# A change to a kernel

A Trainium2 kernel in Tile. Each change is traced through the code before it is run; then its result is given, and at the end why.

## The inputs

From the reference program:

~~~python
D_MODEL = 1024
BATCH = 1
SEQ = 512
DEPTH = 1
CHUNK = 64
EPS = 1e-6
D_MIX = D_MODEL
D_A = D_MIX // 2
A_HEADS = 4
A_HEAD_DIM = D_A // A_HEADS
GMLP_BLOCK = 128
D_B = D_MIX - D_A
B_HEADS = 4
B_KEY_DIM = D_B // B_HEADS
B_VAL_DIM = D_B // B_HEADS
D_BK = B_HEADS * B_KEY_DIM
D_BV = B_HEADS * B_VAL_DIM
D_IN = 2 * D_A + 2 * D_BK + 2 * D_BV
N_GROUPS = 4
EXPERTS_PER_GROUP = 8
N_EXPERTS = N_GROUPS * EXPERTS_PER_GROUP
TOP_K_IN_GROUP = 2
D_EXPERT = D_MODEL // 2
MOE_BLOCK = 256
DEPTH_2 = 2
N_MIXERS = 4
CONV_WIDTH = 3
CONV_DIM = D_MODEL
DIL_WINDOWS = (128, 512, 2048)
DIL_RATES = (1, 4, 16)
DIL_HEADS = 8
DIL_HEAD_DIM = D_MODEL // DIL_HEADS
DIL_DIM = DIL_HEADS * DIL_HEAD_DIM
SWA_HALF = 128
SWA_Q_HEADS = 16
SWA_KV_HEADS = 4
SWA_HEAD_DIM = 64
SWA_DIM = SWA_Q_HEADS * SWA_HEAD_DIM
DIFF_HEADS = 8
DIFF_HEAD_DIM = D_MODEL // (2 * DIFF_HEADS)
DIFF_DIM = DIFF_HEADS * 2 * DIFF_HEAD_DIM
Q_BLOCK = 128
ROPE_THETA = 10000.0
NORM_EPS = 1e-6
SUBLN_EPS = 1e-5
def setup_inputs(seed=0):
    out = dict(first_inputs(seed))
    for name, value in second_inputs(seed + 1).items():
        if name != "x":
            out[name + "_2"] = value
    return out
def setup_inputs(seed=0):
    import zlib
    import numpy as np
    out = dict(_drawn_inputs(seed))
    spreads = {}
    factors = {'gmlp_v_gain': 2.936,
     'hgrn_lower_bounds': 4.022,
     'b_group_router': 6.424,
     'b_expert_router': 3.454,
     'norm_g_2': 5.666,
     'final_g_2': 2.822}
    for name, (base, spread) in spreads.items():
        noise = np.random.default_rng([zlib.crc32(name.encode()), seed]).standard_normal(out[name].shape)
        drawn = base * np.exp(spread * noise) if base else spread * noise
        out[name] = __import__('jax').numpy.asarray(drawn.astype(out[name].dtype))
    for name, factor in factors.items():
        out[name] = (out[name] * factor).astype(out[name].dtype)
    return out
~~~

## The kernel

This version passes the check below. Parts that the changes do not touch are left out, as marked.

~~~python
from collections import deque
from functools import partial
from contextlib import ExitStack
import concourse.bass as bass
import concourse.tile as tile
from concourse import mybir
from concourse._compat import with_exitstack
F32 = mybir.dt.float32
F32R = mybir.dt.float32r
BF = mybir.dt.bfloat16
I32 = mybir.dt.int32
AF = mybir.ActivationFunctionType
OP = mybir.AluOpType
AX = mybir.AxisListType
PSUM = bass.MemoryType.PSUM
S, D = 512, 1024
KT = D // 128
NT = S // 128
NE, NG, EPG = 32, 4, 8
CAP = 64
NEXTRA = 8
NPAIR = NE // 2
HEADS = 8
EPS = 1e-6
BIG = 1.0e6
NEG = -1.0e30
SLOTS = 21
# ... lines 28 to 36 left out
):
    nc = tc.nc
    V, A, P, T = nc.vector, nc.scalar, nc.gpsimd, nc.tensor
    dbg = dbg or {}
    cp = ctx.enter_context(tc.tile_pool(name="const", bufs=1))
    wp = ctx.enter_context(tc.tile_pool(name="big", bufs=SLOTS))
    sp = ctx.enter_context(tc.tile_pool(name="small", bufs=2))
    pp = ctx.enter_context(tc.tile_pool(name="psum", bufs=8, space=PSUM))
    ctx.enter_context(tc.manual_schedule())
    live = [0]
    def W(shape, dt=F32, name="w"):
        live[0] += 1
        return wp.tile(shape, dt, tag="w", name=name)
    def free(*ts):
        live[0] -= len(ts)
    def bank(shape=(128, 512), name="ps"):
        return pp.tile(list(shape), F32, tag="b", name=name)
    def mm(o, l, r, start, stop):
        T.matmul(o, l, r, start=start, stop=stop)
    specs = []
    loaded, parts, wlive = {}, {}, [0]
    at = {"load": 0, "split": 0, "taken": 0, "reserve": 2, "ahead": 2, "depth": 2, "most": SLOTS}
    def want(src, shape, cut=True):
        specs.append((src, shape, cut))
        return len(specs) - 1
    def emit_load():
        j = at["load"]
        src, shape, _ = specs[j]
        loaded[j] = W(shape, name="ld")
        wlive[0] += 0 if specs[j][2] else 1
        nc.sync.dma_start(loaded[j], src)
        at["load"] = j + 1
    def emit_split(cuts=1):
        j = at["split"]
        while at["load"] <= j:
            emit_load()
        _, shape, cut = specs[j]
        at["split"] = j + 1
        if cut:
            raw = loaded.pop(j)
            hi = W(shape, F32R, name="hi")
            lo = W(shape, F32R, name="lo")
            parts[j] = (hi, lo)
            n = shape[1] // cuts
            for a in range(cuts):
                r = slice(a * n, (a + 1) * n)
                A.activation(hi[:, r], raw[:, r], AF.Copy)
                V.tensor_tensor(lo[:, r], raw[:, r], hi[:, r].bitcast(F32), op=OP.subtract)
                if a == cuts - 1:
                    free(raw)
                yield
    def pump():
        while (at["load"] < len(specs) and at["load"] - at["split"] < at["depth"]
               and live[0] < SLOTS - at["reserve"] and wlive[0] < at["most"]):
            emit_load()
    def presplit():
        j = at["split"]
        if j < at["load"] and j < at["taken"] + at["ahead"] and live[0] < SLOTS - 1 and specs[j][2]:
            for _ in emit_split():
                pass
    def get(j):
        while at["split"] <= j:
            for _ in emit_split():
                pass
        at["taken"] = j + 1
        return parts.pop(j) if specs[j][2] else loaded.pop(j)
    side, back = deque(), deque()
    def step(queue):
        while queue:
            try:
                next(queue[0])
                return
            except StopIteration:
                queue.popleft()
    def drain(queue=side):
        while queue:
            step(queue)
    def feat_spec(src, c0):
        return want(src[:, c0:c0 + 256].rearrange("(k p) f -> p k f", p=128), [128, 8, 256])
    def tok_spec(src, c0, order=(0, 1)):
        return [want(src[a * 512:(a + 1) * 512, c0:c0 + 512].rearrange("(k p) f -> p k f", p=128),
                     [128, 4, 512]) for a in order]
    xr = x[0].rearrange("(t p) d -> p t d", p=128)
    h = cp.tile([128, NT, D], F32, name="h")
# ... lines 121 to 129 left out
    for t in range(NT):
        nc.sync.dma_start(h[:, t, :], xr[:, t, :])
        if t == 0:
            nc.sync.dma_start(g1[:, 0, :], norm1_gain[0:1, :].to_broadcast([128, D]))
            emit_load()
    ident = cp.tile([128, 128], F32, name="ident")
    ones = cp.tile([128, 128], F32, name="ones")
    jp = cp.tile([128, 128], F32, name="jp")
    P.iota(jp, pattern=[[1, 128]], base=0, channel_multiplier=-1, allow_small_or_imprecise_dtypes=True)
    V.tensor_scalar(ident, jp, 0.0, None, op0=OP.is_equal)
    mhalf = cp.tile([128, 8], F32, name="mhalf")
    V.memset(mhalf, -0.5)
    def rstd(out, ss, n, eps, w):
        P.tensor_scalar(out, ss, 1.0 / n, eps, op0=OP.mult, op1=OP.add)
        P.tensor_tensor(out, out, mhalf[:, :w], op=OP.pow)
    class Split:
        def __init__(self):
            self.t = {}
        def quad(self, a):
            if a not in self.t:
                self.t[a] = [W([128, 4, 512], F32R, name=n) for n in ("ah", "al")]
            return self.t[a]
        def __getitem__(self, k):
            hi, lo = self.quad(k // 4)
            return hi[:, k % 4, :], lo[:, k % 4, :]
        def free(self):
            for t in self.t.values():
                free(*t)
    def sumsq(t, src, out, junk):
        if t % 4 == 2:
            V.scalar_tensor_tensor(junk[:, 1, :], src, 1.0, src, op0=OP.mult, op1=OP.mult, accum_out=out)
        else:
            A.activation(junk[:, 0, :], src, AF.Square, accum_out=out)
    def turn_split(dst, half, t, src):
        pt = bank()
        c = slice(t * 128, (t + 1) * 128)
        for k in range(4):
            T.transpose(pt[:, k * 128:(k + 1) * 128], src[:, k * 128:(k + 1) * 128], ident)
        p3 = pt.rearrange("p (k s) -> p k s", k=4)
        hi, lo = dst.quad(half)
        A.activation(hi[:, :, c], p3, AF.Copy)
        V.tensor_tensor(lo[:, :, c], p3, hi[:, :, c].bitcast(F32), op=OP.subtract)
    LB, NB2, BS, NGC, BM, CK, CC = 0, 8, 16, 20, 36, 84, 108
    NROW = 116
    rows = cp.tile([NROW, 128], F32, name="rows")
    cols = cp.tile([128, NROW], F32, name="cols")
    ph = ExitStack()
    hp_ = ph.enter_context(tc.tile_pool(name="phase1", bufs=1))
    smask = hp_.tile([128, 512], F32, name="smask")
    cm_f = hp_.tile([128, 128], F32, name="cm_f")
    cmask = hp_.tile([128, 128], I32, name="cmask")
    sv = hp_.tile([128, 4, 2, 4], F32, name="sv")
    so = hp_.tile([128, 4, 4, 2], F32, name="so")
    dec = hp_.tile([128, 4, 8], F32, name="dec")
    lbt = hp_.tile([128, 6, 4], F32, name="lbt")
    lb, oml = lbt[:, 0, :], lbt[:, 1, :]
    RUN = 6
    def run_group(ps, terms, first=True, last=True):
        terms = list(terms)
        for n, (l, r) in enumerate(terms):
            mm(ps, l, r, first and n == 0, last and n == len(terms) - 1)
            if n % RUN == RUN - 1:
                yield
    def passes(pairs):
        for lh, ll, rh, rl in pairs:
            yield lh, rh
            yield lh, rl
            yield ll, rh
    def feat_job(j, act, evac, m0):
        hi, lo = get(j)
        for m in range(2):
            ps = bank()
            c = slice(m * 128, (m + 1) * 128)
            yield from run_group(ps, passes(
                (hi[:, k, c], lo[:, k, c], *act[k]) for k in range(KT)))
            evac(m0 + m, ps)
        free(hi, lo)
    def half_pass(ps, w, act, t, a, first, last):
        c = slice(t * 128, (t + 1) * 128)
        return run_group(ps, passes(
            (act[4 * a + k][0][:, c], act[4 * a + k][1][:, c], w[0][:, k, :], w[1][:, k, :])
            for k in range(4)), first, last)
    def tok_job(js, act, evac, order=(0, 1)):
        ps = {}
        for n, a in enumerate(order):
            w = get(js[n])
            for t in range(NT):
                if n == 0:
                    ps[t] = bank()
                yield from half_pass(ps[t], w, act, t, a, n == 0, n == 1)
                if n == 1:
                    evac(t, ps[t])
            free(*w)
    def tile_job(js, act, evac, order=(0, 1)):
        wts = [get(j) for j in js]
        for t in range(NT):
            ps = bank()
            for n, a in enumerate(order):
                yield from half_pass(ps, wts[n], act, t, a, n == 0, n == 1)
            evac(t, ps)
        free(*[b for w in wts for b in w])
    def drive(gen, every=2, back_every=2):
        n = 0
        for _ in gen:
            n += 1
            pump()
            presplit()
            if n % every == 0:
                step(side)
            if n % back_every == 0:
                step(back)
    mods = {}
    def mod_task(l, eng):
        acc = W([128, 2, D], name="acc")
        m = cp.tile([128, 24], F32, name=f"mod{l}")
        wms = deque()
        todo = [(part, n) for part in range(3) for n in range(4)]
        def load(part, n):
            wm = W([128, 2, D], name="wm")
            eng.dma_start(wm, w_mod_2[l, n * 256:(n + 1) * 256, part * D:(part + 1) * D]
                          .rearrange("(k p) f -> p k f", p=128))
            wms.append(wm)
        load(*todo[0])
        for i, (part, n) in enumerate(todo):
            if i + 1 < len(todo):
                load(*todo[i + 1])
            yield
            wm = wms.popleft()
            dst = acc[:, part % 2, :]
            for k in range(2):
                s = cs[:, 2 * n + k:2 * n + k + 1]
                if n + k == 0:
                    V.tensor_scalar(dst, wm[:, k, :], s, None, op0=OP.mult)
                else:
                    V.scalar_tensor_tensor(dst, wm[:, k, :], s, dst, op0=OP.mult, op1=OP.add)
                yield
            free(wm)
            if n == 3:
                for _ in range(3):
                    yield
                pc = bank()
                for j in range(8):
                    mm(pc[:, j:j + 1], dst[:, j * 128:(j + 1) * 128], ones[:, 0:1], True, True)
                b = BM + 24 * l + 8 * part
                V.tensor_tensor(m[:, 8 * part:8 * part + 8], pc[:, :8], cols[:, b:b + 8], op=OP.add)
                yield
        V.scalar_tensor_tensor(m[:, 8:16], m[:, 8:16], 1.0, cols[:, NGC + 8 * l:NGC + 8 * l + 8],
# ... lines 277 to 280 left out
    def gate_rows(l, gb):
        for a in range(2):
            pt = bank()
            for k in range(4):
                T.transpose(pt[:, k * 128:(k + 1) * 128], mods[l][2][:, 4 * a + k:4 * a + k + 1].to_broadcast([128, 128]), ident)
            A.activation(gb[:, a * 512:(a + 1) * 512], pt, AF.Copy)
    cs = cp.tile([128, 8], F32, name="cs")
    xs = [W([128, 2, D], name="xs") for _ in range(2)]
    junk = W([128, 2, D], name="junk")
    ss1 = cp.tile([128, 8], F32, name="ss1")
    nT = Split()
    def norm1(t):
        x_t = xs[t // 2][:, t % 2, :]
        sumsq(t, h[:, t, :], ss1[:, t:t + 1], junk)
        rstd(ss1[:, 4 + t:5 + t], ss1[:, t:t + 1], D, EPS, 1)
        V.scalar_tensor_tensor(x_t, h[:, t, :], ss1[:, 4 + t:5 + t], g1[:, 0, :], op0=OP.mult, op1=OP.mult)
    def turn1(t):
        for half in range(2):
            turn_split(nT, half, t, xs[t // 2][:, t % 2, half * 512:(half + 1) * 512])
# ... lines 300 to 310 left out
    wsT = rowg[:, 3, :].rearrange("p (g j) -> p g j", g=4)
    nc.sync.dma_start(rowg[:, 0, :], gmlp_v_gain[0:1, :].to_broadcast([128, 512]))
    nc.sync.dma_start(rowg[:, 1, :], hgrn_out_gain[0:1, :].to_broadcast([128, 512]))
    nc.sync.dma_start(ws, gmlp_w_s[0].rearrange("g i j -> i g j"))
# ... lines 315 to 332 left out
        pc = bank()
# ... lines 334 to 337 left out
        V.tensor_scalar(cm_f, jp, 0.0, None, op0=OP.is_ge)
# ... lines 339 to 358 left out
    IV = W([128, 4, 512], name="iv")
    def ev_i(t, ps):
        A.activation(IV[:, t, :], ps, AF.Copy)
# ... lines 362 to 364 left out
    HA, HB = {}, {}
    HO = W([128, 4, 512], name="ho")
    def ev_f(m, ps):
        F, K = HA[m // 2][:, m % 2, :], HA[m // 2][:, 2 + m % 2, :]
        A.activation(F, ps, AF.Sigmoid)
        V.tensor_scalar(F, F, oml[:, m:m + 1], lb[:, m:m + 1], op0=OP.mult, op1=OP.add)
        V.tensor_scalar(K, F, -1.0, 1.0, op0=OP.mult, op1=OP.add)
    def ev_q(m, ps):
        Q = HB[m // 2][:, m % 2, :]
        A.activation(Q, ps, AF.Sigmoid)
        V.tensor_tensor(Q, ps, Q, op=OP.mult)
    def ch(ap):
        return ap.rearrange("p (c s) -> p c s", s=64)
    hgrn_done = []
    def hgrn(a):
# ... lines 380 to 405 left out
        SC, KDT = ([hd[:, i + l, :] for l in range(2)] for i in (0, 2))
        ST = W([128, 2, 8, 128], name="st")
# ... lines 408 to 439 left out
        for l in range(2):
# ... lines 441 to 444 left out
            for n4 in range(4):
# ... lines 446 to 451 left out
                for n in range(max(2 * n4, 1), 2 * n4 + 2):
                    b = n % 2
                    mm(po[64 * b:64 * b + 64, c], B[l][:, n * 64:(n + 1) * 64], st[:, n, :], False, True)
            po3 = po.rearrange("p (t e) -> p t e", e=128)
            sq = sp.tile([128, 512], F32, name="sq", tag="sq")
            A.activation(sq, po, AF.Square)
            V.tensor_reduce(so[:, m, :, 0], sq.rearrange("p (t e) -> p t e", e=128), axis=AX.X, op=OP.add)
            rstd(so[:, m, :, 1], so[:, m, :, 0], 128, EPS, 4)
            V.tensor_tensor(HO[:, :, e], po3, so[:, m, :, 1:2].to_broadcast([128, 4, 128]), op=OP.mult)
            yield
        free(hb, hd, ST)
# ... lines 463 to 469 left out
    GV = W([128, 4, 512], name="gv")
    def ev_v(t, ps):
        gv = GV[:, t, :]
        A.activation(gv, ps, AF.Gelu)
        sq = sp.tile([128, 512], F32, name="sq", tag="sq")
        A.activation(sq, gv, AF.Square)
        V.tensor_reduce(sv[:, t, 0, :], sq.rearrange("p (g e) -> p g e", e=128), axis=AX.X, op=OP.add)
        rstd(sv[:, t, 1, :], sv[:, t, 0, :], 128, EPS, 4)
        g3 = gv.rearrange("p (g e) -> p g e", e=128)
        V.tensor_tensor(g3, g3, sv[:, t, 1, :, None].to_broadcast([128, 4, 128]), op=OP.mult)
        V.tensor_tensor(gv, gv, rowg[:, 0, :], op=OP.mult)
    drive(tok_job(j_v, nT, ev_v), every=1)
    MX = W([128, 4, 512], name="mx")
    def gmlp_mix():
        for n in range(4):
            pm = bank()
            for g in range(4):
                c = slice(g * 128, (g + 1) * 128)
                mm(pm[:, c], wsT[:, g, :], GV[:, n, c], True, True)
            V.tensor_tensor(MX[:, n, :].rearrange("p (g e) -> p g e", e=128),
                            pm.rearrange("p (g e) -> p g e", e=128),
                            cols[:, BS:BS + 4, None].to_broadcast([128, 4, 128]), op=OP.add)
            yield
        free(GV)
    side.append(gmlp_mix())
    cT = Split()
    def ev_g(t, ps):
        while len(hgrn_done) < 2:
            step(side)
        sg = sp.tile([128, 512], F32, name="sg", tag="sg")
        A.activation(sg, ps, AF.Sigmoid)
        V.tensor_tensor(sg, sg, ps, op=OP.mult)
        V.tensor_tensor(sg, sg, rowg[:, 1, :], op=OP.mult)
        V.tensor_tensor(HO[:, t, :], HO[:, t, :], sg, op=OP.mult)
    drive(tok_job(j_g, nT, ev_g))
    free(IV)
    def cat_b():
        yield
        yield
        for t in range(NT):
            turn_split(cT, 1, t, HO[:, t, :])
            yield
        free(HO)
    side.append(cat_b())
    def cat_a(t):
        yield
        turn_split(cT, 0, t, MX[:, t, :])
        yield
    def ev_u(t, ps):
        gu = sp.tile([128, 512], F32, name="gu", tag="sg")
        A.activation(gu, ps, AF.Gelu)
        V.tensor_tensor(MX[:, t, :], MX[:, t, :], gu, op=OP.mult)
        side.append(cat_a(t))
    drive(tok_job(j_u, nT, ev_u), every=1)
    nT.free()
    free(rowg)
    jg, ju, jd = {}, {}, {}
    for p in range(NPAIR):
        for d, w in ((jg, w_gate), (ju, w_up)):
            for a in range(2):
                for e in (2 * p, 2 * p + 1):
                    d[e, a] = want(w[0, e, a * 512:(a + 1) * 512, :].rearrange("(k q) f -> q k f", q=128),
                                   [128, 4, 512], False)
        for a in range(2):
            for e in (2 * p, 2 * p + 1):
                jd[e, a] = want(w_down[0, e, :, a * 512:(a + 1) * 512].rearrange("(k q) f -> q k f", q=128),
                                [128, 4, 512], False)
    def moe_get(j):
        at["split"] = at["taken"] = j + 1
        while at["load"] <= j:
            emit_load()
        return loaded.pop(j)
    ph.close()
    ph = ExitStack()
    rp = ph.enter_context(tc.tile_pool(name="phase2", bufs=1))
    def small(shape, name, dt=F32):
        return rp.tile(shape, dt, name=name)
    wr = small([128, KT, NG + NE], "wr", F32)
    rbias = small([128, NG + NE], "rbias", F32)
    io32 = small([128, NT, NE], "io32", F32)
    P.iota(io32, pattern=[[0, NT], [1, NE]], base=0, channel_multiplier=0, allow_small_or_imprecise_dtypes=True)
    io100 = small([128, NT, NE], "io100", F32)
    V.tensor_scalar(io100, io32, -100.0, None, op0=OP.add)
    io256 = small([128, 256], "io256", F32)
    P.iota(io256, pattern=[[1, 256]], base=0, channel_multiplier=0, allow_small_or_imprecise_dtypes=True)
    pcol = small([128, NPAIR + NEXTRA], "pcol", F32)
    P.iota(pcol, pattern=[[128, NPAIR + NEXTRA]], base=0, channel_multiplier=1, allow_small_or_imprecise_dtypes=True)
    ones_b = small([128, 128], "ones_b", BF)
    V.tensor_copy(ones_b, ones)
    tri_b = small([128, 128], "tri_b", BF)
    V.tensor_scalar(tri_b, jp, 0.0, None, op0=OP.is_gt)
    P.dma_start(wr[:, :, 0:NG], w_group_router[0].rearrange("(k p) g -> p k g", p=128))
    P.dma_start(wr[:, :, NG:], w_expert_router[0].rearrange("(k p) g -> p k g", p=128))
    P.dma_start(rbias[:, 0:NG], b_group_router[0:1, :].to_broadcast([128, NG]))
    P.dma_start(rbias[:, NG:], b_expert_router[0:1, :].to_broadcast([128, NE]))
    n2c = cols[:, NB2:NB2 + 8]
    V.tensor_tensor(wr, wr, n2c[:, :, None].to_broadcast([128, KT, NG + NE]), op=OP.mult)
    hH = [W([128, 2, D], F32R, name="hH") for _ in range(2)]
    hL = [W([128, 2, D], F32R, name="hL") for _ in range(2)]
    ss2 = small([128, 3, NT], "ss2")
    lg = small([128, NT, NG + NE], "lg")
    def route_half(t, a):
        c = slice(a * 512, (a + 1) * 512)
        sq = sp.tile([128, 512], F32, name="sq", tag="sq")
# ... lines 574 to 577 left out
        nr = sp.tile([128, 4, 128], F32, name="nr", tag="sg")
# ... lines 579 to 587 left out
        if a == 0:
            V.tensor_copy(lg[:, t, :], pl[:, :NG + NE])
        else:
            V.tensor_tensor(lg[:, t, :], lg[:, t, :], pl[:, :NG + NE], op=OP.add)
            V.scalar_tensor_tensor(lg[:, t, :], lg[:, t, :], r, rbias, op0=OP.mult, op1=OP.add)
            split_in(t)
        yield
    def split_in(t):
        r = ss2[:, 2, t:t + 1]
        H = hH[t // 2][:, t % 2, :]
        A.activation(H, h[:, t, :], AF.Copy, scale=r)
        V.scalar_tensor_tensor(hL[t // 2][:, t % 2, :], h[:, t, :], r, H.bitcast(F32), op0=OP.mult, op1=OP.subtract)
    def ev_o(a):
        def ev(t, ps):
            c = slice(a * 512, (a + 1) * 512)
            V.tensor_tensor(h[:, t, c], h[:, t, c], ps, op=OP.add)
            side.append(route_half(t, a))
        return ev
    at["depth"], at["reserve"], at["most"] = 30, 4, 8
    drive(tok_job(j_o[0], cT, ev_o(0), (1, 0)), every=1)
    drain(back)
    free(MX)
    at["reserve"] = 2
    drive(tile_job(j_o[1], cT, ev_o(1), (1, 0)), every=1)
    cT.free()
    if "h1" in dbg:
        nc.sync.dma_start(dbg["h1"].rearrange("(t p) d -> p t d", p=128), h)
    at["reserve"], at["most"] = 0, 14
    pump()
    drain()
    def bc(ap, shape):
        return ap.to_broadcast(shape)
    gl = lg[:, :, 0:NG]
    el = lg[:, :, NG:]
    q1 = small([128, 12, NT], "q1")
    gm, gs, gp, gi, m2, w1, w2, tq = (q1[:, n, :] for n in range(8))
    ii, mx = small([128, 2, NT], "ii"), small([128, 2, NT], "mx")
    ga, gb = small([128, NT, NG], "ga"), small([128, NT, NG], "gb")
    ea, eb = small([128, NT, NE], "ea"), small([128, NT, NE], "eb")
    on1 = [small([128, NT, NE], f"on{c}") for c in range(2)]
    mb = small([128, NT, NE], "mb", BF)
    def first_max(src, n, io, m, idx, oh, tmp):
        V.tensor_reduce(m, src, axis=AX.X, op=OP.max)
        V.tensor_tensor(tmp, src, bc(m[:, :, None], [128, NT, n]), op=OP.is_equal)
        V.scalar_tensor_tensor(tmp, tmp, -100.0, io, op0=OP.mult, op1=OP.add)
        V.tensor_reduce(idx, tmp, axis=AX.X, op=OP.min)
        V.tensor_tensor(oh, io100, bc(idx[:, :, None], [128, NT, n]), op=OP.is_equal) if n == NE else \
            V.tensor_tensor(oh, io100[:, :, :NG], bc(idx[:, :, None], [128, NT, n]), op=OP.is_equal)
    first_max(gl, NG, io32[:, :, :NG], gm, gi, ga, gb)
    V.tensor_tensor(gb, gl, bc(gm[:, :, None], [128, NT, NG]), op=OP.subtract)
    A.activation(gb, gb, AF.Exp)
    V.tensor_scalar(ga, ga, -NEG, NEG, op0=OP.mult, op1=OP.add)
# ... lines 640 to 646 left out
    V.tensor_tensor(mb, on1[0], on1[1], op=OP.add)
    pr = bank()
    for t in range(NT):
        c = slice(t * NE, (t + 1) * NE)
        for u in range(t + 1):
            mm(pr[:, c], ones_b if u < t else tri_b, mb[:, u, :], u == 0, u == t)
    c = slice(NT * NE, (NT + 1) * NE)
    for u in range(NT):
        mm(pr[:, c], ones_b, mb[:, u, :], u == 0, u == NT - 1)
    rk = small([128, 2, NT], "rk")
    cnt = small([128, NE], "cnt")
    for c in range(2):
        V.tensor_tensor(eb, pr[:, :NT * NE].rearrange("p (t e) -> p t e", e=NE), on1[c], op=OP.mult)
        V.tensor_reduce(rk[:, c, :], eb, axis=AX.X, op=OP.add)
    V.tensor_copy(cnt, pr[:, NT * NE:(NT + 1) * NE])
    sl, ov = small([128, 2, NT], "sl"), small([128, 2, NT], "ov")
    V.tensor_scalar(sl, ii, float(CAP), 100.0 * CAP, op0=OP.mult, op1=OP.add)
    V.tensor_tensor(sl, sl, rk, op=OP.add)
    V.tensor_scalar(ov, rk, float(CAP), BIG, op0=OP.is_ge, op1=OP.mult)
    V.tensor_tensor(sl, sl, ov, op=OP.add)
    V.tensor_reduce(gs, gb, axis=AX.X, op=OP.add)
    V.tensor_tensor(tq, mx[:, 1, :], mx[:, 0, :], op=OP.subtract)
    A.activation(w2, tq, AF.Exp)
    V.tensor_scalar(w1, w2, 1.0, None, op0=OP.add)
    V.tensor_tensor(w1, w1, gs, op=OP.mult)
    V.reciprocal(w1, w1)
    V.tensor_tensor(w2, w2, w1, op=OP.mult)
    RW = W([128, 4, 512], name="RW")
    def rows_of(n, src):
        pt = bank()
        for t in range(NT):
            T.transpose(pt[:, t * 128:(t + 1) * 128], bc(src[:, t:t + 1], [128, 128]), ident)
        if n % 2:
            A.activation(RW[:, n, :], pt, AF.Copy)
        else:
            V.tensor_copy(RW[:, n, :], pt)
    for n, src in enumerate((sl[:, 0, :], sl[:, 1, :], w1, w2)):
        rows_of(n, src)
    at["reserve"], at["most"] = 0, 12
    pump()
    XT, OT, OHT = {}, {}, {}
    wsl = small([128, 2, NPAIR + NEXTRA], "wsl")
    s256 = small([128, 2, NT], "s256")
    def gather(q):
        V.tensor_scalar(s256, sl, -256.0 * q, None, op0=OP.add)
        og = W([128, 2, NT, 256], F32R, name="og")
        ohr = og[:, 0]
        for t in range(NT):
            V.tensor_scalar(og[:, 1, t, :], io256, s256[:, 0, t:t + 1], None, op0=OP.is_equal)
            V.scalar_tensor_tensor(ohr[:, t, :], io256, s256[:, 1, t:t + 1], og[:, 1, t, :].bitcast(F32),
                                   op0=OP.is_equal, op1=OP.add)
        XT[q] = W([128, KT, 256], name="XT")
        for k in range(KT):
            px = bank()
            n = 0
            for t in range(NT):
                for src in (hH, hL):
                    mm(px[:, :256], src[t // 2][:, t % 2, k * 128:(k + 1) * 128], ohr[:, t, :], n == 0, n == 7)
                    n += 1
            A.activation(XT[q][:, k, :], px[:, :256], AF.Copy, scale=n2c[:, k:k + 1])
        free(og)
    def two_half(ps, lhs, ws, n):
        for k in range(n):
            for e in range(2):
                mm(ps[64 * e:64 * e + 64], lhs(e, k), ws[e, k // 4][:, k % 4, :], k == 0, k == n - 1)
    def pair(p, fetch, between, last=False, drop=False):
        X = XT[p // 2]
        off = (p % 2) * 128
        ms = W([128, 4, 512], name="ms")
        sil, ht = ms[:, 0, :], ms[:, 1, :]
        tmp = sp.tile([128, 512], F32, name="tmp", tag="sq")
        oht = sp.tile([128, 512], F32R, name="oht", tag="sg")
        pc = pcol[:, p:p + 1]
        V.tensor_scalar(tmp, RW[:, 0, :], pc, None, op0=OP.is_equal)
        V.scalar_tensor_tensor(oht, RW[:, 1, :], pc, tmp, op0=OP.is_equal, op1=OP.add)
        for c in range(2):
            V.scalar_tensor_tensor(tmp, RW[:, c, :], pc, RW[:, 2 + c, :], op0=OP.is_equal, op1=OP.mult,
                                   accum_out=wsl[:, c, p:p + 1])
        V.tensor_tensor(wsl[:, 0, p:p + 1], wsl[:, 0, p:p + 1], wsl[:, 1, p:p + 1], op=OP.add)
        def wfree(ws):
            wlive[0] -= len(ws)
            free(*ws.values())
            ws.clear()
            pump()
        pg, pu = bank(), bank()
        for n, ps in enumerate((pg, pu)):
            for a in range(2):
                ws = {(e, 0): fetch(n, e, a) for e in range(2)}
                for k in range(4):
                    for e in range(2):
                        mm(ps[64 * e:64 * e + 64], X[:, 4 * a + k, off + 64 * e:off + 64 * e + 64],
                           ws[e, 0][:, k, :], a + k == 0, 4 * a + k == 7)
                wfree(ws)
        if drop:
            free(X)
        A.activation(sil, pg, AF.Silu)
        V.tensor_tensor(sil, sil, pu, op=OP.mult)
        between()
        pt = bank()
        for k in range(4):
            T.transpose(pt[:, k * 128:(k + 1) * 128], sil[:, k * 128:(k + 1) * 128], ident)
        A.activation(ht, pt, AF.Copy)
        free(ms)
        O = W([128, 2, D], F32R, name="O")
        OT[p] = (O[:, 0, :], O[:, 1, :], O)
        OHT[p] = oht
        for a in range(2):
            po = bank()
            c = slice(a * 512, (a + 1) * 512)
            ws = {(e, 0): fetch(2, e, a) for e in range(2)}
            two_half(po, lambda e, k: ht[:, k * 128 + 64 * e:k * 128 + 64 * e + 64], ws, 4)
            wfree(ws)
            A.activation(OT[p][0][:, c], po, AF.Copy, scale=wsl[:, 0, p:p + 1])
            V.scalar_tensor_tensor(OT[p][1][:, c], po, wsl[:, 0, p:p + 1], O[:, 0, c].bitcast(F32),
                                   op0=OP.mult, op1=OP.subtract)
            if last:
                combine(p, (a,))
    def combine(p, halves=(0, 1)):
        for t in range(NT):
            for a in halves:
                c = slice(a * 512, (a + 1) * 512)
                pb = bank()
                for n in range(2):
                    mm(pb, OHT[p][:, t * 128:(t + 1) * 128], OT[p][n][:, c], n == 0, n == 1)
                V.tensor_tensor(h[:, t, c], h[:, t, c], pb, op=OP.add)
        if halves[-1] == 1:
            free(OT[p][2])
    def static(p):
        return lambda n, e, a: moe_get(jd[2 * p + e, a] if n == 2 else (jg, ju)[n][2 * p + e, a])
    gather(0)
    for p in range(NPAIR):
        def between():
            if p:
                combine(p - 1)
            if p % 2 and p < NPAIR - 1:
                gather(p // 2 + 1)
        pair(p, static(p), between, p == NPAIR - 1, p % 2)
        at["most"] = 10
    xb, xe = small([128, 4, NE], "xb"), small([1, 16, NE], "xe")
    xi, xj = small([1, 17], "xi", I32), small([1, 16], "xj")
    xbas = small([128, 2, NT], "xbas")
    V.tensor_scalar(xb[:, 0, :], cnt, float(CAP), None, op0=OP.is_gt)
    for n in range(2, S // CAP):
        V.scalar_tensor_tensor(xb[:, 0, :], cnt, float(CAP * n), xb[:, 0, :], op0=OP.is_gt, op1=OP.add)
    V.tensor_tensor_scan(xb[:, 1, :], ones[:, :NE], xb[:, 0, :], 0.0, op0=OP.mult, op1=OP.add)
    V.tensor_tensor(xb[:, 2, :], xb[:, 1, :], xb[:, 0, :], op=OP.subtract)
    V.tensor_tensor(xe, xb[0:1, 1:2, :].to_broadcast([1, 16, NE]), io256[0:1, 0:16, None].to_broadcast([1, 16, NE]),
                    op=OP.is_le)
    V.tensor_reduce(xj, xe, axis=AX.X, op=OP.add)
    V.tensor_scalar(xi[:, 0:16], xj, float(NE - 1), None, op0=OP.min)
    V.tensor_copy(xi[:, 16:17], xb[0:1, 1, NE - 1:NE])
    n_more = nc.values_load(xi[0:1, 16:17], min_val=0, max_val=16)
    def dynamic(j):
        ex = [nc.sync.value_load(xi[0:1, 2 * j + e:2 * j + e + 1], min_val=0, max_val=NE - 1) for e in range(2)]
        def fetch(n, e, a):
            t = W([128, 4, 512], name="wx")
            wlive[0] += 1
            src = (w_gate, w_up, w_down)[n][0, bass.ds(ex[e], 1)]
            src = src[:, :, a * 512:(a + 1) * 512] if n == 2 else src[:, a * 512:(a + 1) * 512, :]
            nc.sync.dma_start(t, src.rearrange("o (k q) f -> q (o k) f", q=128))
            return t
        return fetch
    def more_codes():
        for c in range(2):
            V.tensor_tensor(eb, on1[c], xb[:, 2:3, :].to_broadcast([128, NT, NE]), op=OP.mult)
            V.tensor_reduce(xbas[:, c, :], eb, axis=AX.X, op=OP.add)
        V.tensor_scalar(xbas, xbas, float(CAP), CAP * (NE - 1.0), op0=OP.mult, op1=OP.add)
        V.tensor_tensor(xbas, xbas, rk, op=OP.add)
        V.tensor_scalar(ov, rk, float(CAP), -BIG, op0=OP.is_lt, op1=OP.mult)
        V.tensor_tensor(sl, xbas, ov, op=OP.add)
        rows_of(0, sl[:, 0, :])
        rows_of(1, sl[:, 1, :])
    def more(j):
        gather(NPAIR // 2 + j // 2)
        pair(NPAIR + j, dynamic(j), lambda: None, True, True)
    at["most"] = 0
    with tc.If(n_more > 0):
        more_codes()
        more(0)
    with tc.If(n_more > 2):
        for j in range(1, NEXTRA):
            with tc.If(n_more > 2 * j):
                more(j)
    at["most"] = 10
    free(*hL, *hH, RW)
    ph.close()
    ph = ctx.enter_context(ExitStack())
    rp = ph.enter_context(tc.tile_pool(name="phase3", bufs=1))
    if "h2" in dbg:
        nc.sync.dma_start(dbg["h2"].rearrange("(t p) d -> p t d", p=128), h)
    def load_row(src):
        t = W([128, 2, D], name="row")
        nc.scalar.dma_start(t[:, 0, :], src.to_broadcast([128, D]))
        return t
    ci = conv_w_in_2[0]
    j_c = [[feat_spec(ci, g * D + 256 * j) for g in (1, 2, 0, 3)] for j in range(4)]
    j_co = [tok_spec(conv_w_out_2[0], 512 * a) for a in range(2)]
    di = dil_w_in_2[0]
    j_d = [[feat_spec(di, g * D + 256 * hp) for g in (3, 4, 5, 0, 1, 2, 6, 7)] for hp in range(4)]
    j_do = [tok_spec(dil_w_out_2[0], 512 * a) for a in range(2)]
    def norm_part(t, xs2, junk, ss, fg=None):
        c = h[:, t, :]
        if fg is not None:
            sumsq(t, c, ss[:, 0, t:t + 1], junk)
            rstd(ss[:, 1, t:t + 1], ss[:, 0, t:t + 1], D, EPS, 1)
            V.scalar_tensor_tensor(c, c, ss[:, 1, t:t + 1], fg[:, 0, :], op0=OP.mult, op1=OP.mult)
        sumsq(t + 1, c, ss[:, 2, t:t + 1], junk)
        rstd(ss[:, 3, t:t + 1], ss[:, 2, t:t + 1], D, EPS, 1)
        V.tensor_scalar(xs2[t // 2][:, t % 2, :], c, ss[:, 3, t:t + 1], None, op0=OP.mult)
    def norm_evac(l, banks, dst, order=False):
        sh, sc, _ = mods[l]
        for k in range(KT):
            val = sp.tile([128, 512], F32, name="sq", tag="sq")
            src, out_ = banks[k], val
            if order:
                src = src.rearrange("p (i c) -> p c i", c=4)
                out_ = val.rearrange("p (c i) -> p c i", c=4)
            hi, lo = dst[k]
            A.activation(out_, src, AF.Identity, bias=sh[:, k:k + 1], scale=sc[:, k:k + 1])
            if k % 2:
                A.activation(hi, val, AF.Copy)
            else:
                V.tensor_copy(hi, val)
            V.tensor_tensor(lo, val, hi.bitcast(F32), op=OP.subtract)
    def transposes(t, xs2, banks, ks):
        for k in ks:
            T.transpose(banks[k][:, t * 128:(t + 1) * 128], xs2[t // 2][:, t % 2, k * 128:(k + 1) * 128], ident)
    at.update(ahead=2, depth=2, reserve=2, most=SLOTS)
    fg = load_row(final_gain[None, :])
    xs = [W([128, 2, D], name="xs") for _ in range(2)]
    junk = W([128, 2, D], name="junk")
    ssx = rp.tile([128, 4, NT], F32, name="ssx")
    banks = [bank(name="tb") for _ in range(KT)]
    for t in range(NT):
        norm_part(t, xs, junk, ssx, fg)
        transposes(t, xs, banks, range(KT))
    if "x2" in dbg:
        nc.sync.dma_start(dbg["x2"].rearrange("(t p) d -> p t d", p=128), h)
    free(*xs, junk, fg)
    hT = Split()
    norm_evac(0, banks, hT)
    yT = Split()
    back.append(mod_task(1, P))
    consts2 = {}
    def mask_task():
        rope = rp.tile([128, 4, 512], F32, name="rope")
        nc.scalar.dma_start(rope[:, 0, :], rope_cos)
        nc.scalar.dma_start(rope[:, 1, :], rope_sin)
        msk = rope[:, 2:4, :].bitcast(BF).rearrange("p a (b f) -> p (a b) f", b=2)
        for c in range(4):
            md = sp.tile([128, 512], F32, name="md", tag="sg")
            P.iota(md.rearrange("p (c j) -> p c j", c=4), pattern=[[-1, 4], [-4, 128]], base=c,
                   channel_multiplier=4, allow_small_or_imprecise_dtypes=True)
            V.tensor_tensor(md, md, md, op=OP.mult)
            V.tensor_scalar(msk[:, c, :], md, 4096.0, NEG, op0=OP.is_gt, op1=OP.mult)
            yield
        m2k = rp.tile([128, 256], F32, name="m2k")
        V.tensor_tensor(m2k[:, 0:128], jp, jp, op=OP.mult)
        V.tensor_scalar(m2k[:, 0:128], m2k[:, 0:128], 4096.0, NEG, op0=OP.is_gt, op1=OP.mult)
        md = sp.tile([128, 512], F32, name="md", tag="sg")
        mi = md[:, 0:128].bitcast(I32)
        V.tensor_scalar(mi, jp, 0.25, None, op0=OP.mult)
        V.tensor_scalar(md[:, 128:256], mi, 4.0, None, op0=OP.mult)
        V.tensor_tensor(md[:, 128:256], md[:, 128:256], jp, op=OP.is_equal)
        V.tensor_scalar(m2k[:, 128:256], md[:, 128:256], -NEG, NEG, op0=OP.mult, op1=OP.add)
        consts2["m"] = (rope, msk, m2k)
        yield
    back.append(mask_task())
    CV = {}
    def ev_conv(j, g):
        def ev(m, ps):
            if g == 0 and m == 0:
                CV[j] = W([128, 2, 2, 512], name="cv")
            k = 2 * j + m
# ... lines 921 to 929 left out
            elif g == 2:
                V.tensor_tensor(cv, ps, cv, op=OP.mult)
            else:
                A.activation(t, ps, AF.Silu)
                V.tensor_tensor(cv, cv, t, op=OP.mult)
                hi, lo = yT[k]
                A.activation(hi, cv, AF.Copy)
                V.tensor_tensor(lo, cv, hi.bitcast(F32), op=OP.subtract)
                if m == 1:
                    free(CV[j])
        return ev
    for j in range(4):
        for g in range(4):
# ... lines 943 to 945 left out
    def gated(l, gb):
        gate_rows(l, gb)
        def add(t, a, ps):
            c = slice(a * 512, (a + 1) * 512)
            tm = sp.tile([128, 512], F32, name="sg", tag="sg")
            V.tensor_tensor(tm, ps, gb[:, c], op=OP.mult)
            V.tensor_tensor(h[:, t, c], h[:, t, c], tm, op=OP.add)
        return add
    xs = [W([128, 2, D], name="xs") for _ in range(2)]
    junk = W([128, 2, D], name="junk")
    gb0 = W([128, 2, D], name="gb")
    add0 = gated(0, gb0[:, 0, :])
    def ev_co(a, t, ps):
        add0(t, a, ps)
        if a == 1:
            norm_part(t, xs, junk, ssx)
# ... lines 962 to 971 left out
    hT = Split()
    norm_evac(1, banks, hT, True)
    rope, msk, m2k = consts2["m"]
    yT = Split()
    QK, ZV = {}, {}
    SCALE = 128.0 ** -0.5
    def ev_rope(hp, g, kq):
        def ev(m, ps):
            dst = QK[hp, g][:, 2 * kq + m, :]
            sw = sp.tile([128, 512], F32, name="sq", tag="sq")
            A.activation(sw[0:64], ps[64:128], AF.Copy)
            A.activation(sw[64:128], ps[0:64], AF.Copy)
            V.tensor_tensor(dst, ps, rope[:, 0, :], op=OP.mult)
            P.tensor_tensor(sw, sw, rope[:, 1, :], op=OP.mult)
            V.tensor_tensor(dst, dst, sw, op=OP.add)
        return ev
    def v_job(hp):
        hi, lo = get(j_d[hp][6])
        v = ZV[hp][:, 2:4, :].rearrange("p a (b f) -> p (a b) f", b=2)
        for t in range(NT):
            ps = bank()
            c = slice(t * 128, (t + 1) * 128)
            yield from run_group(ps[:, :256], passes(
                (hT[k][0][:, c], hT[k][1][:, c], hi[:, k, :], lo[:, k, :])
                for k in range(KT)))
            A.activation(v[:, t, :], ps[:, :256], AF.Copy)
        free(hi, lo)
    def ev_z(hp):
        def ev(m, ps):
            A.activation(ZV[hp][:, m, :], ps, AF.Silu)
        return ev
    st8 = rp.tile([128, 2, 8], F32, name="st8")
    def attend(hp, m):
# ... lines 1005 to 1007 left out
        v = ZV[hp][:, 2:4, :].rearrange("p a (b f) -> p (a b) f", b=2)[:, :, m * 128:(m + 1) * 128]
        at_ = W([128, 2, 1024], name="at")
        pT = W([128, 4, 512], name="pT")
        def score(c):
            cs_ = slice(c * 128, (c + 1) * 128)
            s1, s2 = bank(), bank()
            mm(s1, q[0][:, cs_], k_[0], True, True)
            for g in (1, 2):
                mm(s2[:, (g - 1) * 128:g * 128], q[g][:, cs_], k_[g][:, cs_], True, True)
            p = at_[:, c % 2, :]
            st = st8[:, c % 2, :]
# ... lines 1019 to 1026 left out
        def turn(c):
            pt = bank()
            for j in range(4):
                T.transpose(pt[:, j * 128:(j + 1) * 128], at_[:, c % 2, j * 128:(j + 1) * 128], ident)
            A.activation(pT[:, :, c * 128:(c + 1) * 128], pt.rearrange("p (j s) -> p j s", j=4), AF.Copy)
# ... lines 1032 to 1044 left out
        y = sp.tile([128, 512], F32, name="sq", tag="sq")
# ... lines 1046 to 1048 left out
        A.activation(hi, y, AF.Copy)
        V.tensor_tensor(lo, y, hi.bitcast(F32), op=OP.subtract)
        free(at_, pT)
        if m == 1:
# ... lines 1053 to 1071 left out
    ssf = rp.tile([128, 2, NT], F32, name="ssf")
    outr = out[0].rearrange("(t p) d -> p t d", p=128)
    def ev_do(a, t, ps):
        add1(t, a, ps)
        if a == 1:
            c = h[:, t, :]
            sumsq(t, c, ssf[:, 0, t:t + 1], junk)
            rstd(ssf[:, 1, t:t + 1], ssf[:, 0, t:t + 1], D, EPS, 1)
            V.scalar_tensor_tensor(ot[t // 2][:, t % 2, :], c, ssf[:, 1, t:t + 1], fg2[:, 0, :],
                                   op0=OP.mult, op1=OP.mult)
            nc.sync.dma_start(outr[:, t, :], ot[t // 2][:, t % 2, :])
# ... lines 1083 to 1086 left out
_INS = ['x', 'norm1_gain', 'w_in', 'gmlp_v_gain', 'gmlp_w_s', 'gmlp_b_s', 'hgrn_lower_bounds',
# ... lines 1088 to 1091 left out
def _rope_tables():
    import numpy as np
    inv = np.float32(10000.0) ** (-np.arange(0, 128, 2, dtype=np.float32) / np.float32(128))
    ang = np.arange(S, dtype=np.float32)[:, None] * inv[None, :].astype(np.float32)
    order = np.arange(S).reshape(128, 4).T.reshape(-1)
    c, s = np.cos(ang)[order].T, np.sin(ang)[order].T
    return (np.ascontiguousarray(np.concatenate([c, c], 0), np.float32),
            np.ascontiguousarray(np.concatenate([-s, s], 0), np.float32))
def kernel(**inputs):
# ... lines 1101 to 1108 left out
    for name, a in given.items():
        arrays[f"in_{name}_dram"] = a
        args.append(nc.dram_tensor(f"in_{name}_dram", a.shape, mybir.dt.from_np(a.dtype),
                                   kind="ExternalInput").ap())
    args.append(nc.dram_tensor("out_0_dram", (1, S, D), F32, kind="ExternalOutput").ap())
# ... lines 1114 to 1118 left out
~~~

## The check

Each version is built for the chip and then run in the instruction-level simulator with its race detector on. The run must end, and the outputs must be finite and agree with the reference within bounds. A version can fail by a data race, a semaphore race, a deadlock, NaN or inf, wrong values, a read of memory that it has not written, or a refusal by the build. The simulator fills memory that was never written with NaN and refuses most reads of bytes that still belong to an earlier tile. Tile gives a tile its slot at its first write; tiles of one tag take their slots in the order in which the code first writes them, while other ready work may be reordered; a deadlock over slots is found when the kernel is built.

## Change 1, to the kernel above

~~~diff
--- before.py
+++ after.py
@@ -55,7 +55,7 @@
         T.matmul(o, l, r, start=start, stop=stop)
     specs = []
     loaded, parts, wlive = {}, {}, [0]
-    at = {"load": 0, "split": 0, "taken": 0, "reserve": 2, "ahead": 2, "depth": 2, "most": SLOTS}
+    at = {"load": 0, "split": 0, "taken": 0, "reserve": 2, "ahead": 2, "depth": 2, "most": SLOTS, "last": 10000}
     def want(src, shape, cut=True):
         specs.append((src, shape, cut))
         return len(specs) - 1
@@ -86,7 +86,7 @@
                     free(raw)
                 yield
     def pump():
-        while (at["load"] < len(specs) and at["load"] - at["split"] < at["depth"]
+        while (at["load"] < min(at["last"], len(specs)) and at["load"] - at["split"] < at["depth"]
                and live[0] < SLOTS - at["reserve"] and wlive[0] < at["most"]):
             emit_load()
     def presplit():
@@ -672,7 +672,7 @@
     V.reciprocal(w1, w1)
     V.tensor_tensor(w2, w2, w1, op=OP.mult)
     RW = W([128, 4, 512], name="RW")
-    def rows_of(n, src):
+    def rows_of(RW, n, src):
         pt = bank()
         for t in range(NT):
             T.transpose(pt[:, t * 128:(t + 1) * 128], bc(src[:, t:t + 1], [128, 128]), ident)
@@ -680,15 +680,16 @@
             A.activation(RW[:, n, :], pt, AF.Copy)
         else:
             V.tensor_copy(RW[:, n, :], pt)
+    WT = RW
     for n, src in enumerate((sl[:, 0, :], sl[:, 1, :], w1, w2)):
-        rows_of(n, src)
+        rows_of(RW, n, src)
     at["reserve"], at["most"] = 0, 12
     pump()
     XT, OT, OHT = {}, {}, {}
     wsl = small([128, 2, NPAIR + NEXTRA], "wsl")
     s256 = small([128, 2, NT], "s256")
-    def gather(q):
-        V.tensor_scalar(s256, sl, -256.0 * q, None, op0=OP.add)
+    def gather(q, codes=None):
+        V.tensor_scalar(s256, sl if codes is None else codes, -256.0 * q, None, op0=OP.add)
         og = W([128, 2, NT, 256], F32R, name="og")
         ohr = og[:, 0]
         for t in range(NT):
@@ -709,7 +710,7 @@
         for k in range(n):
             for e in range(2):
                 mm(ps[64 * e:64 * e + 64], lhs(e, k), ws[e, k // 4][:, k % 4, :], k == 0, k == n - 1)
-    def pair(p, fetch, between, last=False, drop=False):
+    def pair(p, fetch, RW, between, last=False, drop=False):
         X = XT[p // 2]
         off = (p % 2) * 128
         ms = W([128, 4, 512], name="ms")
@@ -720,7 +721,7 @@
         V.tensor_scalar(tmp, RW[:, 0, :], pc, None, op0=OP.is_equal)
         V.scalar_tensor_tensor(oht, RW[:, 1, :], pc, tmp, op0=OP.is_equal, op1=OP.add)
         for c in range(2):
-            V.scalar_tensor_tensor(tmp, RW[:, c, :], pc, RW[:, 2 + c, :], op0=OP.is_equal, op1=OP.mult,
+            V.scalar_tensor_tensor(tmp, RW[:, c, :], pc, WT[:, 2 + c, :], op0=OP.is_equal, op1=OP.mult,
                                    accum_out=wsl[:, c, p:p + 1])
         V.tensor_tensor(wsl[:, 0, p:p + 1], wsl[:, 0, p:p + 1], wsl[:, 1, p:p + 1], op=OP.add)
         def wfree(ws):
@@ -773,29 +774,21 @@
             free(OT[p][2])
     def static(p):
         return lambda n, e, a: moe_get(jd[2 * p + e, a] if n == 2 else (jg, ju)[n][2 * p + e, a])
-    gather(0)
-    for p in range(NPAIR):
-        def between():
-            if p:
-                combine(p - 1)
-            if p % 2 and p < NPAIR - 1:
-                gather(p // 2 + 1)
-        pair(p, static(p), between, p == NPAIR - 1, p % 2)
-        at["most"] = 10
     xb, xe = small([128, 4, NE], "xb"), small([1, 16, NE], "xe")
     xi, xj = small([1, 17], "xi", I32), small([1, 16], "xj")
     xbas = small([128, 2, NT], "xbas")
-    V.tensor_scalar(xb[:, 0, :], cnt, float(CAP), None, op0=OP.is_gt)
-    for n in range(2, S // CAP):
-        V.scalar_tensor_tensor(xb[:, 0, :], cnt, float(CAP * n), xb[:, 0, :], op0=OP.is_gt, op1=OP.add)
-    V.tensor_tensor_scan(xb[:, 1, :], ones[:, :NE], xb[:, 0, :], 0.0, op0=OP.mult, op1=OP.add)
-    V.tensor_tensor(xb[:, 2, :], xb[:, 1, :], xb[:, 0, :], op=OP.subtract)
-    V.tensor_tensor(xe, xb[0:1, 1:2, :].to_broadcast([1, 16, NE]), io256[0:1, 0:16, None].to_broadcast([1, 16, NE]),
-                    op=OP.is_le)
-    V.tensor_reduce(xj, xe, axis=AX.X, op=OP.add)
-    V.tensor_scalar(xi[:, 0:16], xj, float(NE - 1), None, op0=OP.min)
-    V.tensor_copy(xi[:, 16:17], xb[0:1, 1, NE - 1:NE])
-    n_more = nc.values_load(xi[0:1, 16:17], min_val=0, max_val=16)
+    def count_more():
+        V.tensor_scalar(xb[:, 0, :], cnt, float(CAP), None, op0=OP.is_gt)
+        for n in range(2, S // CAP):
+            V.scalar_tensor_tensor(xb[:, 0, :], cnt, float(CAP * n), xb[:, 0, :], op0=OP.is_gt, op1=OP.add)
+        V.tensor_tensor_scan(xb[:, 1, :], ones[:, :NE], xb[:, 0, :], 0.0, op0=OP.mult, op1=OP.add)
+        V.tensor_tensor(xb[:, 2, :], xb[:, 1, :], xb[:, 0, :], op=OP.subtract)
+        V.tensor_tensor(xe, xb[0:1, 1:2, :].to_broadcast([1, 16, NE]), io256[0:1, 0:16, None].to_broadcast([1, 16, NE]),
+                        op=OP.is_le)
+        V.tensor_reduce(xj, xe, axis=AX.X, op=OP.add)
+        V.tensor_scalar(xi[:, 0:16], xj, float(NE - 1), None, op0=OP.min)
+        V.tensor_copy(xi[:, 16:17], xb[0:1, 1, NE - 1:NE])
+        return nc.values_load(xi[0:1, 16:17], min_val=0, max_val=16)
     def dynamic(j):
         ex = [nc.sync.value_load(xi[0:1, 2 * j + e:2 * j + e + 1], min_val=0, max_val=NE - 1) for e in range(2)]
         def fetch(n, e, a):
@@ -813,21 +806,38 @@
         V.tensor_scalar(xbas, xbas, float(CAP), CAP * (NE - 1.0), op0=OP.mult, op1=OP.add)
         V.tensor_tensor(xbas, xbas, rk, op=OP.add)
         V.tensor_scalar(ov, rk, float(CAP), -BIG, op0=OP.is_lt, op1=OP.mult)
-        V.tensor_tensor(sl, xbas, ov, op=OP.add)
-        rows_of(0, sl[:, 0, :])
-        rows_of(1, sl[:, 1, :])
+        V.tensor_tensor(xbas, xbas, ov, op=OP.add)
+        for c in range(2):
+            rows_of(RX, c, xbas[:, c, :])
     def more(j):
-        gather(NPAIR // 2 + j // 2)
-        pair(NPAIR + j, dynamic(j), lambda: None, True, True)
-    at["most"] = 0
-    with tc.If(n_more > 0):
-        more_codes()
-        more(0)
-    with tc.If(n_more > 2):
-        for j in range(1, NEXTRA):
-            with tc.If(n_more > 2 * j):
-                more(j)
-    at["most"] = 10
+        gather(NPAIR // 2 + j // 2, xbas)
+        pair(NPAIR + j, dynamic(j), RX, lambda: None, True, True)
+    RX = small([128, 2, 512], "RX")
+    gather(0)
+    LATE = NPAIR - 2
+    n_more = None
+    for p in range(NPAIR):
+        if p == LATE:
+            combine(p - 1)
+            at["most"] = 0
+            with tc.If(n_more > 0):
+                more_codes()
+                more(0)
+            with tc.If(n_more > 2):
+                for j in range(1, NEXTRA):
+                    with tc.If(n_more > 2 * j):
+                        more(j)
+            at["most"] = 10
+        def between():
+            if p and p != LATE:
+                combine(p - 1)
+            if p % 2 and p < NPAIR - 1:
+                gather(p // 2 + 1)
+        at["last"] = jg[2 * LATE, 0] if p < LATE else len(specs)
+        pair(p, static(p), RW, between, p == NPAIR - 1, p % 2)
+        at["most"] = 10
+        if p == 0:
+            n_more = count_more()
     free(*hL, *hH, RW)
     ph.close()
     ph = ctx.enter_context(ExitStack())
~~~

### Trace

1. Hunks in order.
 - `at` gains `"last": 10000`, and `pump` bounds its loads by `min(at["last"], len(specs))`.
 - `rows_of` takes its destination. `WT = RW` aliases the weight rows. `gather` takes optional `codes`. `pair` takes its row-code tile as `RW` and reads weights from `WT[:, 2 + c, :]`.
 - The static loop moves below the overflow setup, and the counting is wrapped in `count_more()`, called after pair 0.
 - `more_codes` writes `xbas` instead of `sl`, and RX instead of RW rows 0 and 1.
 - `RX = small([128, 2, 512], "RX")` is a new SBUF tile in pool `phase2`.
 - The overflow `tc.If` blocks move before pair `LATE` = 14. `at["last"]` is set per trip.

2. Names and first reads. `RX` is a closure name in `more_codes` and `more`; it is bound before the loop that calls them. Its bytes are written by `rows_of(RX, c, xbas[:, c, :])` for c = 0 (V copy) and c = 1 (A copy), all [128, 512]. `pair` reads `RW[:, 0, :]`, `RW[:, 1, :]` and `RW[:, c, :]`, so rows 0 and 1 only. Rows 2 and 3 come from `WT`, the original RW tile, which has four rows. No out-of-range index appears.

3. Are codes right in both modes? Static pairs use `sl` with scale 64 and base 6400, `ii` being shifted by -100. Previously `sl` was overwritten by the overflow codes after all static work. Now pairs 14 and 15 follow the overflow, and `V.tensor_tensor(xbas, xbas, ov, op=OP.add)` leaves `sl` alone. Their row codes in RW are untouched too. `gather(7)` runs in `between` of p = 13 with `codes` None, so it reads `sl`. `gather(8 + j // 2, xbas)` gets [128, 2, 4], matching `s256`. The values agree with the old ones.

4. Combines. Trip 0: none. Trip 1: `combine(0)`. Trip 13: `combine(12)` and `gather(7)`. Trip 14: `combine(13)` is called before the If, and `p != LATE` suppresses the second. Trip 15: `combine(14)`, then its own halves through `last=True`. Each O tile is added and freed once. Adding overflow terms to h before pairs 14 and 15 changes only rounding order.

5. Register and count. `n_more` is loaded once after pair 0 and read at p = 14. `count_more` reads `cnt`, `ones` and `io256`, all written before. `xi` is written there before `nc.sync.value_load` inside `dynamic`. `xb[:, 2:3, :]` is also produced there. Nothing later rewrites these tiles.

6. Weight prefetch across the If. Could a static load be left in flight around a conditional block? For p < 14, `at["last"] = jg[28, 0]`, the first spec of pair 14. After pair 13 has taken its loads, `wlive` is 0. In the block `at["most"] = 0`, so `wlive[0] < at["most"]` is false in every `wfree`. Live slots at entry are hH 2, hL 2, RW 1, XT[7] 1, which is 6. Even/odd overflow work adds XT, og or ms, O and two weights, far below 21.

7. Does a skipped `If` upset counts? The Python counters run over each body once: `gather` frees og, `drop=True` frees X, `combine` frees O. They return to 6. Closed by those `free` calls.

8. Phase 3 uses a stale bound. At p = 15 `at["last"] = len(specs)` is fixed before the later `want` calls, so `pump` never loads phase-3 specs. `get` still works: `while at["load"] <= j: emit_load()` in `emit_split`. That costs overlap, not correctness, and lowers slot use.

9. Engine rules. V reads RX and WT, both SBUF with start partition 0. `T.transpose` takes `bc(src[:, t:t+1], ...)` from `xbas`, F32 as before. No GpSimd access to PSUM is added.

10. Space. RX is 2 × 512 × 4 = 4096 B per partition, so the total matters. The Trainium skill's SBUF page gives 224 KiB less 16 KiB of DMA scratch, about 208 KiB, i.e. 212992 B. Sizes below are padded to 32 B.
 - `big`: 21 slots × 8192 = 172032.
 - `small`: tags "sq" and "sg", 2 × 2 × 2048 = 8192.
 - `const`: h 16384; ident, ones, jp 1536; mhalf 32; rows 512; cols 480; cs 32; ss1 32; mod0 and mod1 192. Sum 19200.
 - Together 199424.

11. `phase2`, before: wr 1152, rbias 160, io32 512, io100 512, io256 1024, pcol 96, ones_b 256, tri_b 256, ss2 64, lg 576, q1 192 give 4800. ii and mx 64, ga and gb 128, ea and eb 1024, on0 and on1 1024, mb 256 give 7296. rk 32, cnt 128, sl and ov 64, wsl 192, s256 32 give 7744. xb 512, xe 16 × 32 × 4 = 2048 (one partition, reserved on all), xi 96, xj 64, xbas 32 give 10496.

12. Before: 199424 + 10496 = 209920, which fits with 3072 B spare, consistent with the passing version. After: 209920 + 4096 = 214016, which is 1024 B above 212992. Can anything offset this? `phase1` is closed by `ph.close()` and is not counted. `phase3` opens later. No tile was removed by the diff: RW stays four rows in its slot, and every `xb`, `xe`, `xi` tile remains. Unpadded, the sum falls by under 150 B, which does not recover 1024. Left-out lines could only add tiles.

13. Does the order of pool use save it? `const`, `big` and `small` stay open for the whole kernel. The mod tiles sit in `cp`; even dropping mod1 (96 B) leaves an excess.

14. Weighing. The logic of the move holds: codes, combines, slots and register use all close. The one fault is static and independent of schedule: the added 4 KiB RX tile exceeds the room of about 3 KiB left in SBUF. Residual doubt lies in the word "about" for the 208 KiB limit. The forecast is that the build will refuse the kernel for lack of SBUF space.

Verdict before the run: the build refuses it (chance of passing: 23 in 100).

### Result

The version was refused by the build.

~~~text
ValueError: Not enough space for pool "phase2" with 14.25 kb per partition, max_allocated=0 in MemoryType.SB. There was 13.09375 kb per partition left
  Pool allocated at kernel.py:544
  line 1125, in kernel: kernel_body(tc, *args)
~~~

## Trying a fix

Step 12 found it: the message's 14.25 kb is its 10496 + 4096 B, and 13.09375 kb is 13408 B, so 1184 B must go. `xe` reserves 2048 B for two adjacent uses; an equally large transient "sq" slot can hold it, leaving `RX` intact.

~~~diff
--- before.py
+++ after.py
@@ -775,5 +775,5 @@
     def static(p):
         return lambda n, e, a: moe_get(jd[2 * p + e, a] if n == 2 else (jg, ju)[n][2 * p + e, a])
-    xb, xe = small([128, 4, NE], "xb"), small([1, 16, NE], "xe")
+    xb = small([128, 4, NE], "xb")
     xi, xj = small([1, 17], "xi", I32), small([1, 16], "xj")
     xbas = small([128, 2, NT], "xbas")
@@ -784,7 +784,8 @@
         V.tensor_tensor_scan(xb[:, 1, :], ones[:, :NE], xb[:, 0, :], 0.0, op0=OP.mult, op1=OP.add)
         V.tensor_tensor(xb[:, 2, :], xb[:, 1, :], xb[:, 0, :], op=OP.subtract)
-        V.tensor_tensor(xe, xb[0:1, 1:2, :].to_broadcast([1, 16, NE]), io256[0:1, 0:16, None].to_broadcast([1, 16, NE]),
+        xe = sp.tile([128, 16, NE], F32, name="xe", tag="sq")
+        V.tensor_tensor(xe[0:1, :, :], xb[0:1, 1:2, :].to_broadcast([1, 16, NE]), io256[0:1, 0:16, None].to_broadcast([1, 16, NE]),
                         op=OP.is_le)
-        V.tensor_reduce(xj, xe, axis=AX.X, op=OP.add)
+        V.tensor_reduce(xj, xe[0:1, :, :], axis=AX.X, op=OP.add)
         V.tensor_scalar(xi[:, 0:16], xj, float(NE - 1), None, op0=OP.min)
         V.tensor_copy(xi[:, 16:17], xb[0:1, 1, NE - 1:NE])
~~~

Pool "phase2" falls to 12544 B, or 12.25 kb, leaving 864 B. The "sq" slots stay 2048 B. `xe` is written and reduced within `count_more`, between pair 0's `tmp` and pair 1's, and only its written partition is read. The remaining risk is a fault hidden by the refusal: `n_more` held over thirteen pairs, or the conditional blocks standing before pair 14. Slot counts there stay below 21, so passing is likely. Chance of passing: 82 in 100.

The patched version deadlocked.

~~~text
DeadlockException: Deadlock detected!
Tile og_4481 (needed by I-4459, BassTileConditionalBlock from kernel.py::824) is waiting for a slot of tag 'w' of pool 'big' (bufs=21); only 6 of that tag's slots are held (by RW_1893, XT_4317, hH_1412, hH_1413, hL_1414, hL_1415), but this control-flow block can't start until as many are free as its body uses.
If the tiles on a line above must be live at the same time, raise bufs= for their tag or give some of them another tag.
  line 1125, in kernel: with _tile.TileContext(nc) as tc:
~~~

### A second try, on top of the first

The first fault is gone: "phase2" fits, and a fault that the refusal hid now shows. Line 824 is `with tc.If(n_more > 0)`. The message lists six held slots, leaving 15 of 21. `more(0)` first-writes 16 tiles of tag "w": `og`, `XT`, `ms`, `O` and twelve `wx`. Before the change only `RW`, `hH` and `hL` were held there, five tiles, leaving 16. The change moved the block after trip 13, whose `between` runs `gather(7)`, so `XT[7]` stays held across it for pair 14. Likely that sixth tile makes the block one slot short; step 6 counted live tiles instead. The repair makes `gather(7)` follow the conditional blocks. Since overflow codes live in `xbas`, `sl` is still intact there. This restores five held tiles for the second `tc.If` too.

~~~diff
--- before.py
+++ after.py
@@ -830,8 +830,9 @@
                         more(j)
             at["most"] = 10
+            gather(p // 2)
         def between():
             if p and p != LATE:
                 combine(p - 1)
-            if p % 2 and p < NPAIR - 1:
+            if p % 2 and p + 1 < LATE:
                 gather(p // 2 + 1)
         at["last"] = jg[2 * LATE, 0] if p < LATE else len(specs)
~~~

At both conditional blocks the held tiles are `RW`, two `hH` and two `hL`, as in the version that passed, so 16 slots are free. Trips 1 to 11 gather as before; trip 13 no longer does, and `gather(7)` runs once before pair 14 with `sl` unchanged. No space is added. What remains is that these tiles and `n_more` now live past or up to the blocks, and that runtime faults have not yet been exercised. Chance of passing: 82 in 100.

The patched version passed the check.

The pass confirms that the space fits with `xe` in a "sq" slot and that the blocks can start with five "w" tiles held. Together the last two runs bear out the count of 16 for the first block's body: 15 free slots were too few, and the 16 that the code now leaves free are enough. Not run on a chip. It cures both faults, giving up `gather(7)` inside trip 13. "Slot counts there stay below 21" was false: the run before found too few slots. `xe` could instead have shared the bytes of `RX`.

## Why change 1 failed

A pool must fit in what the open pools leave, by the message; padding to 32 B is Tile's rule, and the shapes come from the code. Before the change the pool fitted; adding `RX` with every other tile kept carried it over.

The second rule is also the message's, for the block that it names: that block can't start until as many slots are free as its body uses, here for the 16 tiles that it first-writes. The old place behind the static loop met it.

On a chip. The build refuses this version, so no program exists and nothing reaches a chip.

The trace in hindsight. The forecast was right, by the right cause, but a second fault lay behind it. Steps 10 to 12 decided the first. Step 6 missed the second: "far below 21" counts tiles live at one moment, not the slots that the block needs free at its start. Step 14 repeats this: its "slots" do not "all close", and the space was not "the one fault".

Step 12 is off in two places. "1024 B above" is 1184 B, and "3072 B spare" is 13408 − 10496 = 2912 B. Step 10's "199424" omits 160 B if the limit is 212992 B, since 212992 − 13408 = 199584.

The first message gives the room left for this pool, not the total, so it does not settle the exact limit behind "about 208 KiB". The overflow order before pair 14 passes the check in the patched version, though no message shows whether the inputs entered the conditional bodies.

To carry over. When a change adds a tile to an SBUF pool, add up that pool in padded bytes per partition, each tag as its largest tile times its `bufs`, and compare it with what the open pools leave, allowing for tiles in lines not printed. When it moves a conditional block, or changes the tiles held at its start or written in its body, recount the slots held at its start against those its body uses.
